# A change to a kernel

A Trainium2 kernel in raw Bass. Each change is traced through the code before it is run; then its result is given, and at the end why.

## The inputs

From the reference program:

~~~python
D_MODEL = 2048
BATCH = 1
SEQ = 256
DEPTH = 1
HY_WIDTH = D_MODEL // 2
HY_ORDER = 2
FILT_EMB = 33
FILT_BANDS = (FILT_EMB - 1) // 2
FILT_HIDDEN = 64
MIN_DECAY = math.log(1e-2) / 1.5
MAX_DECAY = math.log(1e-2) / 0.3
SG_CHUNK = 128
SG_GROUPS = 8
SG_WIDTH = D_MODEL // 2
SG_HEAD_DIM = SG_WIDTH // SG_GROUPS
N_HY_COLS = 3 * HY_WIDTH
N_SG_COLS = 2 * SG_WIDTH
N_GATE_COLS = 2 * D_MODEL
N_IN = N_HY_COLS + N_SG_COLS + N_GATE_COLS
N_EXPERT_GROUPS = 4
EXPERTS_PER_GROUP = 4
N_EXPERTS = N_EXPERT_GROUPS * EXPERTS_PER_GROUP
TOP_K_INNER = 2
D_EXPERT = D_MODEL // 4
EPS = 1e-6
kernel_name = 'hybrid_hyena_sgu_hmoe_encoder'
~~~

The reference program's inputs, by name, type and shape:

~~~text
x: float32 [1, 256, 2048]
g_mix: float32 [1, 2048]
w_in: float32 [1, 2048, 9216]
b_in: float32 [1, 9216]
conv_w: float32 [1, 3, 3072]
conv_b: float32 [1, 3072]
filt_w1: float32 [1, 33, 64]
filt_b1: float32 [1, 64]
filt_w2: float32 [1, 64, 64]
filt_b2: float32 [1, 64]
filt_w3: float32 [1, 64, 4096]
filt_freq: float32 [1, 64]
hy_skip: float32 [1, 2, 1024]
sg_ln_g: float32 [1, 1024]
sg_ln_b: float32 [1, 1024]
sg_w: float32 [1, 8, 128, 128]
sg_b: float32 [1, 8, 128]
w_hy_out: float32 [1, 1024, 2048]
w_sg_out: float32 [1, 1024, 2048]
w_out: float32 [1, 2048, 2048]
g_ffn: float32 [1, 2048]
w_rg: float32 [1, 2048, 4]
b_rg: float32 [1, 4]
w_re: float32 [1, 4, 2048, 4]
b_re: float32 [1, 4, 4]
w_gate: float32 [1, 16, 2048, 512]
w_up: float32 [1, 16, 2048, 512]
w_down: float32 [1, 16, 512, 2048]
g_final: float32 [2048]
~~~

## The kernel

This version passes the check below. Parts that the changes do not touch are left out, as marked.

~~~python
import math
from contextlib import ExitStack
import concourse.bass as bass
from concourse import mybir
F32 = mybir.dt.float32
F32R = mybir.dt.float32r
I32 = mybir.dt.int32
ACT = mybir.ActivationFunctionType
ALU = mybir.AluOpType
AX = mybir.AxisListType.X
P = 128
L = 256
TB = L // P
D = 2048
KD = D // P
W = D // 2
CT = W // P
N = 512
# ... lines 19 to 23 left out
GROUPS, PER = 4, 4
FE = D // 4
CAP = 128
EPS = 1e-6
UK = 2
RAW, SPLIT = 8, 4
# ... lines 30 to 35 stand in the diff
def static_le(value, bound):
    return isinstance(value, int) and value <= bound
def build(nc, x, w_in, w_hy_out, w_sg_out, w_out, w_gate, w_up, w_down, b_in, filt_w3, hy_skip,
          ln_g, ln_b, g_ffn, g_final, b_router,
# ... lines 40 to 42 left out
    with ctx:
        def sb(name, shape, dt=F32):
            return ctx.enter_context(nc.sbuf_tensor(name, shape, dt))
        def sem(name):
            return ctx.enter_context(nc.semaphore(name))
        def region(name, words, *layouts):
            made = []
            for layout in layouts:
                with ExitStack() as sub:
                    made.append([sub.enter_context(nc.sbuf_tensor(n, s, d)) for n, s, d in layout])
# ... lines 53 to 57 left out
        feat_hi = sb("feat_hi", [P, KD * L], F32R)
        feat_lo = sb("feat_lo", [P, KD * L], F32R)
        mid_hi = sb("mid_hi", [P, CT * L], F32R)
        mid_lo = sb("mid_lo", [P, CT * L], F32R)
        wide = sb("wide", [P, TB * D])
        ident = sb("ident", [P, P])
        before = sb("before", [P, P])
        ones = sb("ones", [P, P])
        slots = sb("slots", [P, CAP])
# ... lines 67 to 74 left out
        wr = sb("wr", [P, KD, 20])
        brt = sb("brt", [P, TB, 20])
        stat = sb("stat", [P, 64])
        var = sb("var", [P, 4, TB])
        rstd = sb("rstd", [P, 4, TB])
        minus_half = sb("minus_half", [P, TB])
        (x_tok,), (prod_y, k_resp), (zt, zpad), (x2_tok,) = region(
# ... lines 82 to 84 left out
            [("zt", [P, TB, N], F32), ("zpad", [P, 4, L + 2], F32)],
            [("x2_tok", [P, TB, D], F32)])
        (z_all, v_tok), (_, yhy_hi, yhy_lo), (gf_row, h_t), moe = region(
            "region_z", 4 * CT * L,
# ... lines 89 to 99 stand in the diff
             ("hp_skip", [1, N], F32)],
            [("lng", [P, W], F32), ("lnb", [P, W], F32), ("sgw", [P, 8, P], F32)],
            [("filt_a", [P, L], F32), ("filt_b", [P, L], F32), ("filt_c", [P, L], F32), ("w1s", [EMB, HID], F32),
             ("w2s", [HID, P], F32), ("zp", [EMB, L], F32)],
            [("gl_row", [P, D], F32)])
        filt_a, filt_b, filt_c, w1s, w2s, zp = filt_mem
        vt = z_all[:, 0]
# ... lines 107 to 116 stand in the diff
        rounds = sb("rounds", [P, 1], I32)
        bank = ctx.enter_context(nc.psum_tensor("bank", [P, 8, N], F32))
        ld = [sem(f"weights_loaded_{i}") for i in range(RAW)]
        hi_done, lo_done, unit_done = sem("hi_done"), sem("lo_done"), sem("unit_done")
        bias_in = [sem("bias_in_0"), sem("bias_in_1")]
# ... lines 122 to 130 stand in the diff
            "xr_lo", "xr_t", "y_out", "y_ready", "yg_hi", "yg_lo", "yhy_hi_s", "yhy_lo_s", "ysg", "ysg_hi", "ysg_lo",
            "ysg_t", "z_t", "zpad_ready", "zt_ready")}
        class Order:
            def __init__(self, eng, s):
                self.eng, self.s, self.base, self.k = eng, s, 0, 0
            def link(self, ins):
                ins.then_inc(self.s, 1)
                self.k += 1
                self.eng.wait_ge(self.s, self.base + self.k)
            def enter(self, base):
                self.base, self.k = base, 0
        feat_hi_k = feat_hi[:].rearrange("p (k t) -> p k t", k=KD)
        feat_lo_k = feat_lo[:].rearrange("p (k t) -> p k t", k=KD)
        mid_hi_k = mid_hi[:].rearrange("p (k t) -> p k t", k=CT)
# ... lines 145 to 152 stand in the diff
        vt_c = vt.rearrange("p (c t) -> p c t", c=CT)
        z_flat = z_all[:].rearrange("p r n -> p (r n)")
        def pair(c):
# ... lines 156 to 158 left out
        def _(sp):
            def load(idx8, u, src):
                n = 8 * idx8 + u - RAW + 1
                if not static_le(n, 0):
                    sp.wait_ge(lo_done, n)
                sp.dma_start(raw[:, u % RAW], src).then_inc(ld[u % RAW], 16)
            def rows(w):
# ... lines 166 to 169 left out
            def bias_chunk(k, col):
                sp.dma_start(bias[:, k], b_in[0:1, bass.ds(col, N)].partition_broadcast(P)).then_inc(bias_in[k], 16)
# ... lines 172 to 195 left out
            sp.wait_ge(S["ot_ready"], 5)
            for b in range(TB):
                sp.dma_start(x2_tok[:, b], x[0, b * P:(b + 1) * P]).then_inc(S["x_again"], 16)
# ... lines 199 to 201 left out
            def expert(i8, pos, e, kinds):
                for kind in kinds:
                    if kind in "gu":
                        w = (w_gate if kind == "g" else w_up)[0]
                        for u in range(8):
                            src = w[bass.ds(e, 1), u * UK * P:(u + 1) * UK * P, :].rearrange(
# ... lines 208 to 218 left out
            def group(i8, g):
                pos = expert(i8, 0, g * PER, "gu")
                for e in range(1, PER):
                    pos = expert(i8, pos, g * PER + e, "gu")
                    pos = expert(i8, pos, g * PER + e - 1, "d")
                assert expert(i8, pos, g * PER + PER - 1, "d") == 96
# ... lines 225 to 241 left out
                pool.tensor_tensor(rstd[:, n], var[:, n], minus_half[:], ALU.pow).then_inc(S["rstd_ready"], 1)
        @block.scalar
        def _(act):
# ... lines 245 to 251 left out
            def splits(i8, lo_, hi_, hooks={}):
                for u in range(lo_, hi_):
                    split_hi(i8, u)
                    for f in hooks.get(u, ()):
                        f()
# ... lines 257 to 323 left out
            def h3_load(o, h):
# ... lines 325 to 330 left out
                act.dma_start(hp_skip[:], hy_skip[0, bass.ds(o, 1), h * N:(h + 1) * N]).then_inc(S[f"h3_in_{h}"], 16)
# ... lines 332 to 337 left out
            def k_evac(s):
                act.wait_ge(S["k_mm"], s + 1)
                for q in range(2):
                    ins = nc.scalar.activation(k_resp[:, 2 * q:2 * q + 2], bank[:, 4 + 2 * q:6 + 2 * q], ACT.Copy)
                ins.then_inc(S["k_ready"], 1)
            def sigmoid(n):
                act.wait_ge(S["biased"], n + 5)
                nc.scalar.activation(sig[:], sig[:], ACT.Sigmoid).then_inc(S["sig_ready"], 1)
            def next_h3(s, o, h):
                act.wait_ge(S["hsd_ready"], s + 1)
                h3_load(o, h)
            h3_load(0, 0)
            with act.Fori(0, 2) as o:
# ... lines 351 to 357 left out
                act.wait_ge(S["hsd_ready"], 2 * o + 2)
                h3_load(1, 0)
            act.wait_ge(S["ot_ready"], 5)
            nc.scalar.activation(yhy_hi[:], vt, ACT.Copy).then_inc(S["yhy_hi_s"], 1)
            with act.Fori(0, 2) as o:
                splits(D8 + 3 * o, 0, 24, {
# ... lines 364 to 366 left out
            act.dma_start(gf_row[:], g_ffn.partition_broadcast(P)).then_inc(S["gf_in"], 16)
            act.wait_ge(S["h3_in_0"], 192)
            act.dma_start(gl_row[:], g_final.partition_broadcast(P)).then_inc(S["gl_in"], 16)
# ... lines 370 to 429 stand in the diff
                                     accum_out=stat[:, 20 + b:21 + b]).then_inc(S["sumsq3"], 1)
        @block.vector
        def _(dve):
            order = Order(dve, S["dve_order"])
            link = order.link
            V = nc.vector
            def splits(i8, lo_, hi_, hooks={}):
                for u in range(lo_, hi_):
                    dve.wait_ge(hi_done, 8 * i8 + u + 1)
                    V.tensor_tensor(w_lo[:, u % SPLIT], raw[:, u % RAW], w_hi[:, u % SPLIT],
                                    ALU.subtract).then_inc(lo_done, 1)
                    for f in hooks.get(u, ()):
                        f()
            def mean_square(n, src):
                V.tensor_scalar(var[:, n], src, 1.0 / D, EPS, ALU.mult, ALU.add).then_inc(S["var_ready"], 1)
            dve.wait_ge(S["sumsq"], TB)
            mean_square(0, stat[:, 0:2])
            for q in range(KD // 2):
                for j in range(2):
                    k = 2 * q + j
                    dve.wait_ge(S["xr_hi"], 2 * q + 2)
                    V.scalar_tensor_tensor(feat_lo_k[:, k], bank[:, 4 + q % 4, j * L:(j + 1) * L], g_mix[:, k:k + 1],
                                           feat_hi_k[:, k], ALU.mult, ALU.subtract).then_inc(S["xr_lo"], 1)
# ... lines 453 to 464 left out
            V.tensor_scalar(a2[:, 1], a2[:, 0], fvec[:, 3:4], None, ALU.mult).then_inc(S["a2_ready"], 1)
            def sg_add(c, par):
                dve.wait_ge(unit_done, 8 * (A8 + c) + 8)
                dve.wait_ge(bias_in[par], 16 * (c // 2 + 1))
                for b in range(TB):
                    ins = V.tensor_tensor(wide_t[:, b, c * N:(c + 1) * N], pair(par)[:, b], bias[:, par], ALU.add)
                ins.then_inc(S["biased"], 1)
# ... lines 472 to 474 left out
            def layer_norm():
                dve.wait_ge(S["gelu_done"], 4)
# ... lines 477 to 488 left out
                    V.tensor_tensor(v, v, lnb[:], ALU.add).then_inc(S["ln_done"], 1)
# ... lines 490 to 533 left out
            dve.sem_inc(S["ot_ready"], 1)
            dve.sem_inc(S["merged_ready"], 1)
            def h_evac(s, o, h):
                dve.wait_ge(S["filt_mm"], s + 1)
                dve.wait_ge(S[f"h3_in_{h}"], 64 * o + 64)
                link(V.tensor_tensor(prod_y[:, 0:2], bank[:, 4:6], dec[:], ALU.mult))
                link(V.tensor_tensor(prod_y[0:1, 0], prod_y[0:1, 0], hp_skip[:], ALU.add))
                V.tensor_tensor(prod_y[:, 2:4], bank[:, 6:8], dec[:], ALU.mult).then_inc(S["hsd_ready"], 1)
# ... lines 542 to 559 left out
            def gate_add(n, par, turn):
                dve.wait_ge(bias_in[par], 16 * (turn + 3))
                for b in range(TB):
                    ins = V.tensor_tensor(sig[:, b], bank[:, b], bias[:, par], ALU.add)
                ins.then_inc(S["biased"], 1)
            def merge(n, chunk, add):
                dve.wait_ge(S["sig_ready"], n + 1)
                dst = wide_t[:, :, bass.ds(chunk * N, N)]
                if add:
                    link(V.tensor_tensor(sig[:], bank[:, 2:4], sig[:], ALU.mult))
                    V.tensor_tensor(dst, dst, sig[:], ALU.add).then_inc(S["merged_ready"], 1)
                else:
                    V.tensor_tensor(dst, bank[:, 2:4], sig[:], ALU.mult).then_inc(S["merged_ready"], 1)
            def gate_done(i8, u):
                dve.wait_ge(unit_done, 8 * i8 + u)
            def turn(i8, n0, t0, o, add, extra):
                hooks = {}
# ... lines 577 to 593 left out
            k0 = order.base + order.k
# ... lines 595 to 607 left out
            V.tensor_tensor(yhy_lo[:], vt, yhy_hi[:], ALU.subtract).then_inc(S["yhy_lo_s"], 1)
            k0 = order.base + order.k
            per = 2
            with dve.Fori(0, 2) as o:
                order.enter(k0 + per * o)
                turn(D8 + 3 * o, 4 + 2 * o, 2 + o, o, True, {})
                assert order.k == per, order.k
            order.enter(k0 + 2 * per)
            for q in range(KD // 2):
                dve.wait_ge(S["m_hi"], q + 1)
                V.tensor_tensor(feat_lo[:, q * N:(q + 1) * N], bank[:, 4 + q % 4], feat_hi[:, q * N:(q + 1) * N],
# ... lines 619 to 647 stand in the diff
                return v.unsqueeze(2).to_broadcast([P, TB, 4])
            mg, m1, m2 = stat[:, 24:26], stat[:, 26:28], stat[:, 28:30]
            tie = stat[:, 30:32]
            def first_max(dst, vals, m):
                link(V.tensor_reduce(m, vals, AX, ALU.max))
                link(V.tensor_tensor(dst, vals, bc4(m), ALU.is_equal))
# ... lines 654 to 659 stand in the diff
            link(V.tensor_tensor(oh[:, 0], lg, bc4(mg), ALU.subtract))
            dve.sem_inc(S["r_log"], 1)
            dve.sem_inc(S["oh_ready"], 1)
            sel = lesel[:].rearrange("p b (g e) -> p b g e", g=GROUPS)
            for b in range(TB):
                link(V.tensor_tensor(sel[:, b], le[:, b], G1[:, b].unsqueeze(2).to_broadcast([P, 4, 4]), ALU.mult))
            link(V.tensor_reduce(le1, sel.rearrange("p b g e -> p b e g"), AX, ALU.add))
            first_max(E1, le1, m1)
            link(V.scalar_tensor_tensor(le2, E1, -3.0e38, le1, ALU.mult, ALU.add))
# ... lines 669 to 674 stand in the diff
            dve.wait_ge(S["r_exp2"], 1)
            t2, w1_, w2_ = stat[:, 16:18], stat[:, 34:36], stat[:, 36:38]
            link(V.tensor_scalar(w1_, t2, 1.0, None, ALU.add))
            link(V.tensor_tensor(w1_, w1_, psel, ALU.mult))
            link(V.reciprocal(w1_, w1_))
            link(V.tensor_tensor(w2_, w1_, t2, ALU.mult))
# ... lines 681 to 759 stand in the diff
            mean_square(3, stat[:, 20:22])
            dve.wait_ge(S["rstd_ready"], 4)
            for b in range(TB):
                V.scalar_tensor_tensor(wide_t[:, b], x2_tok[:, b], rstd[:, 3, b:b + 1], gl_row[:],
                                       ALU.mult, ALU.mult).then_inc(S["y_out"], 1)
        @block.tensor
        def _(pe):
            mm = nc.tensor.matmul
            def gemm(i8, u0, n, lhs, acc, hooks={}, rows=TB, start=True, stop=True, k0=0, kend=None):
                hi, lo = lhs
                for u in range(n):
                    pe.wait_ge(lo_done, 8 * i8 + u0 + u + 1)
                    s = (u0 + u) % SPLIT
                    for j in range(UK):
                        k = k0 + UK * u + j
                        first, last_k = start and u == 0 and j == 0, stop and u == n - 1 and j == UK - 1
                        for b in range(rows):
                            cols = slice(b * P, (b + 1) * P)
                            mm(acc[b], hi[:, k, cols], w_hi[:, s, j], start=first, stop=False)
                            mm(acc[b], hi[:, k, cols], w_lo[:, s, j], start=False, stop=False)
                            last = mm(acc[b], lo[:, k, cols], w_hi[:, s, j], start=False, stop=last_k)
                    last.then_inc(unit_done, 1)
                    for f in hooks.get(u0 + u, ()):
                        f()
                return last
            def acc(p):
                return [bank[:, 2 * p], bank[:, 2 * p + 1]]
            feat = (feat_hi_k, feat_lo_k)
# ... lines 788 to 792 left out
            for q in range(KD // 2):
                if q >= 4:
                    pe.wait_ge(S["xr_lo"], 2 * (q - 4) + 2)
                for j in range(2):
                    for b in range(TB):
                        k = 2 * q + j
                        last = nc.tensor.transpose(bank[:, 4 + q % 4, j * L + b * P:j * L + (b + 1) * P],
                                                   wide_t[:, b, k * P:(k + 1) * P], ident[:])
                last.then_inc(S["xr_t"], 1)
            pe.wait_ge(S["xr_lo"], KD)
            pe.wait_ge(S["filt_in"], 48)
            mm(bank[0:HID, 4, 0:L], w1s[:], zp[:], start=True, stop=True).then_inc(S["f_mm"], 1)
# ... lines 805 to 862 left out
            def transform(rhs_c, rhs_s):
                for f in range(4):
                    rhs = rhs_c if f < 2 else rhs_s
                    for b in range(TB):
                        last = mm(bank[:, 4 + f], dft_f[:, b, f * P:(f + 1) * P], rhs[b], start=b == 0, stop=b == TB - 1)
                return last
            def response(s):
                pe.wait_ge(S["hsd_ready"], s + 1)
                pe.wait_ge(S["tables_in"], 32)
                transform([prod_y[:, 0], prod_y[:, 1]], [prod_y[:, 2], prod_y[:, 3]]).then_inc(S["k_mm"], 1)
            def spectrum(s, h):
                pe.wait_ge(S["k_ready"], s + 1)
                v = [v_tok[:, b, h * N:(h + 1) * N] for b in range(TB)]
                transform(v, v).then_inc(S["u_mm"], 1)
            def inverse(s):
                pe.wait_ge(S["y_ready"], s + 1)
                for j in range(4):
                    for f in range(4):
                        last = mm(bank[:, 4 + j // 2, (j % 2) * L:(j % 2 + 1) * L], prod_y[:, f, j * P:(j + 1) * P],
                                  dft_i[:, f], start=f == 0, stop=f == 3)
                last.then_inc(S["inv_mm"], 1)
            def turn(i8, n0, o, proj, hooks):
                pe.wait_ge(S["biased"], n0 + 4)
                gemm(i8, 0, 8, feat, acc(0), hooks)
                pe.wait_ge(S["merged_ready"], n0 + 1)
# ... lines 888 to 890 left out
                pe.wait_ge(S["merged_ready"], n0 + 2)
# ... lines 892 to 906 left out
            with pe.Fori(0, 2) as o:
                turn(D8 + 3 * o, 4 + 2 * o, o, yhy, {})
            pe.wait_ge(S["merged_ready"], 9)
            for q in range(KD // 2):
                if q >= 4:
                    pe.wait_ge(S["m_lo"], q - 3)
                for j in range(2):
                    for b in range(TB):
                        k = 2 * q + j
                        last = nc.tensor.transpose(bank[:, 4 + q % 4, j * L + b * P:j * L + (b + 1) * P],
# ... lines 917 to 1016 stand in the diff
    t = np.linspace(0.0, 1.0, L, dtype=f32)[:, None]
    bands = np.linspace(1e-4, (EMB - 1) // 2 - 1, (EMB - 1) // 2, dtype=f32)
    w = (f32(2.0 * math.pi / L) * np.arange(L, dtype=f32))[:, None]
# ... lines 1020 to 1036 left out
def kernel(**inputs):
# ... lines 1038 to 1041 left out
    def cols(v, order=None):
# ... lines 1043 to 1073 left out
~~~

## The check

Each version is built for the chip and then run in the instruction-level simulator with its race detector on. The run must end, and the outputs must be finite and agree with the reference within bounds. A version can fail by a data race, a semaphore race, a deadlock, NaN or inf, wrong values, a read of memory that it has not written, or a refusal by the build. The simulator fills memory that was never written with NaN and refuses most reads of bytes that still belong to an earlier tile.

## Change 1, to the kernel above

~~~diff
--- before.py
+++ after.py
@@ -30,6 +30,7 @@
 MAGIC = 1.5 * 2.0 ** 23
 PI_HI = 6.28125
 PI_LO = 2.0 * math.pi - PI_HI
+GATHER_AT, GATHER_BANK = [81, 84, 87, 90], [3, 0, 1, 3]
 GATE_AT = [0] + [16 + 24 * e for e in range(PER - 1)]
 DOWN_AT = [32 + 24 * e for e in range(PER - 1)] + [88]
 A8, B8, C8, D8, E8, M8 = 0, 4, 10, 16, 22, 26
@@ -89,11 +90,11 @@
             [("z_all", [P, 3, CT * L], F32), ("v_tok", [P, TB, W], F32)],
             [("skip_v", [P, CT * L], F32), ("yhy_hi", [P, CT * L], F32R), ("yhy_lo", [P, CT * L], F32R)],
             [("gf_row", [P, D], F32), ("h_t", [P, KD, L], F32)],
-            [("sil", [P, N], F32), ("prod", [P, N], F32), ("perm", [P, TB, CAP], F32R),
-             ("perm_f", [P, TB, CAP], F32), ("perm_t", [P, TB * CAP], F32R), ("skip_m", [P, L], F32),
+            [("sil", [P, N], F32), ("prod", [P, N], F32), ("perm", [P, TB, CAP], F32),
+             ("perm_t", [P, TB * CAP], F32R), ("skip_m", [P, 2 * L], F32),
              ("y_hi", [P, D], F32R), ("y_lo", [P, D], F32R),
              ("act_hi", [P, 2, N], F32R), ("act_lo", [P, 2, N], F32R)])
-        sil, prod, perm, perm_f, perm_t, _, y_hi, y_lo, act_hi, act_lo = moe
+        sil, prod, perm, perm_t, _, y_hi, y_lo, act_hi, act_lo = moe
         (dft_f, dft_i, dec, w3s, hp_skip), (lng, lnb, sgw), filt_mem, (gl_row,) = region(
             "region_t", 8 * N,
             [("dft_f", [P, TB, N], F32), ("dft_i", [P, 4, L], F32), ("dec", [P, TB, N], F32), ("w3s", [P, N], F32),
@@ -107,10 +108,8 @@
         a2 = sb("a2", [P, 2, L])
         sig = sb("sig", [P, TB, N])
         oh = sb("oh", [P, 12, TB, 4])
-        posi = sb("posi", [P, 8, TB])
+        posi = sb("posi", [P, 9, TB])
         comb = sb("comb", [P, TB, 4])
-        comb_hi = sb("comb_hi", [P, TB, 4], F32R)
-        comb_lo = sb("comb_lo", [P, TB, 4], F32R)
         combg = sb("combg", [P, 4])
         lesel = sb("lesel", [P, TB, 16])
         logits = sb("logits", [P, TB, 20])
@@ -122,9 +121,9 @@
         S = {n: sem(n) for n in (
             "a2_ready", "act_hi_s", "act_lo_s", "act_order", "act_t", "biased", "comb_mm", "combg_s", "consts_in",
             "conv_done", "dve_order", "f_arg", "f_mm", "f_sin", "filt_in", "filt_mm", "ga_hi", "ga_lo", "ga_mm",
-            "gelu_done", "gf_in", "gl_in", "h3_in_0", "h3_in_1", "h_ev_act", "h_ev_dve", "h_hi_s", "h_lo_s", "h_ready", "h_tr",
-            "half_in", "hsd_ready", "inv_mm", "k_mm", "k_ready", "ln_done", "m_hi", "m_lo", "m_t", "merged_ready",
-            "mix_done", "moe_done", "oh_ready", "ot_ready", "out_done", "perm_r", "perm_ready", "perm_t_s",
+            "gelu_done", "gf_in", "gl_in", "h3_in_0", "h3_in_1", "h_ev_act", "h_ev_dve", "h_ready", "h_tr",
+            "h_norm", "half_in", "hsd_ready", "inv_mm", "k_mm", "k_ready", "ln_done", "m_hi", "m_lo", "m_t", "merged_ready",
+            "mix_done", "moe_done", "oh_ready", "ot_ready", "out_done", "perm_ready", "perm_t_s",
             "perm_tr", "pos_mm", "prod_done", "r_exp", "r_exp2", "r_log", "r_m12", "r_mm", "route_ready",
             "rstd_ready", "sc_add", "sc_mm", "sg_in", "sig_ready", "silu_done", "sumsq", "sumsq2", "sumsq3",
             "tables_in", "u_mm", "v_t", "var_ready", "vtok_ready", "x_again", "x_in", "x_mid", "xr", "xr_hi",
@@ -145,8 +144,6 @@
         mid_lo_k = mid_lo[:].rearrange("p (k t) -> p k t", k=CT)
         yhy_hi_k = yhy_hi[:].rearrange("p (k t) -> p k t", k=CT)
         yhy_lo_k = yhy_lo[:].rearrange("p (k t) -> p k t", k=CT)
-        h_hi = feat_hi[:].rearrange("p (b d) -> p b d", b=TB)
-        h_lo = feat_lo[:].rearrange("p (b d) -> p b d", b=TB)
         xg_hi = mid_hi[:].rearrange("p (k s) -> p k s", k=KD)
         xg_lo = mid_lo[:].rearrange("p (k s) -> p k s", k=KD)
         wide_t = wide[:].rearrange("p (b d) -> p b d", b=TB)
@@ -370,60 +367,83 @@
             for q in range(KD // 2):
                 act.wait_ge(S["m_t"], q + 1)
                 nc.scalar.activation(feat_hi[:, q * N:(q + 1) * N], bank[:, 4 + q % 4], ACT.Copy).then_inc(S["m_hi"], 1)
-            splits(E8, 0, 8)
-            with act.Fori(1, 4) as c:
-                splits(E8 + c, 0, 8)
-            act.wait_ge(S["x_mid"], 4)
+            def square(c):
+                act.wait_ge(S["x_mid"], c + 1)
+                for b in range(TB):
+                    nc.scalar.activation(sig[:, b], x2_tok[:, b, c * N:(c + 1) * N], ACT.Square,
+                                         accum_out=stat[:, 48 + 4 * b + c:49 + 4 * b + c]).then_inc(S["sumsq2"], 1)
+            def h_evac(c):
+                act.wait_ge(S["h_tr"], c + 1)
+                nc.scalar.activation(h_t[:, 4 * c:4 * c + 2].rearrange("p k t -> p (k t)"), bank[:, 4],
+                                     ACT.Copy).then_inc(S["h_ev_act"], 1)
+            hooks = {}
+            for c in range(3):
+                hooks[8 * c + 12] = [lambda c=c: square(c)]
+                hooks[8 * c + 15] = [lambda c=c: h_evac(c)]
+            splits(E8, 0, 32, hooks)
+            square(3)
+            h_evac(3)
+            act.wait_ge(S["rstd_ready"], 3)
+            act.wait_ge(S["h_tr"], 4)
             for b in range(TB):
-                nc.scalar.activation(wide_t[:, b], x2_tok[:, b], ACT.Square,
-                                     accum_out=stat[:, 4 + b:5 + b]).then_inc(S["sumsq2"], 1)
-            for b in range(TB):
-                act.wait_ge(S["h_ready"], b + 1)
-                nc.scalar.activation(h_hi[:, b], wide_t[:, b], ACT.Copy).then_inc(S["h_hi_s"], 1)
-            for q in range(0, KD // 2, 2):
-                act.wait_ge(S["h_tr"], q + 1)
-                nc.scalar.activation(h_t[:, 2 * q:2 * q + 2].rearrange("p k t -> p (k t)"), bank[:, 4 + q % 4],
-                                     ACT.Copy).then_inc(S["h_ev_act"], 1)
+                nc.scalar.activation(wide_t[:, b], wide_t[:, b], ACT.Copy,
+                                     scale=rstd[:, 2, b:b + 1]).then_inc(S["h_norm"], 1)
+            nc.scalar.activation(perm_t[:, 0:P], ident[:], ACT.Copy, scale=0.0)
+            nc.scalar.activation(perm_t[:, P:2 * P], ident[:], ACT.Copy, scale=0.0).then_inc(S["perm_t_s"], 1)
             act.wait_ge(S["r_log"], 1)
             nc.scalar.activation(oh[:, 1], oh[:, 0], ACT.Exp).then_inc(S["r_exp"], 1)
             act.wait_ge(S["r_m12"], 1)
             nc.scalar.activation(stat[:, 16:18], stat[:, 14:16], ACT.Exp).then_inc(S["r_exp2"], 1)
-            def group(i8, i, g):
-                act.wait_ge(S["perm_ready"], i + 1)
-                nc.scalar.activation(perm[:], perm_f[:], ACT.Copy).then_inc(S["perm_r"], 1)
-                act.wait_ge(S["perm_tr"], i + 1)
-                nc.scalar.activation(perm_t[:], bank[:, 3, 0:L], ACT.Copy).then_inc(S["perm_t_s"], 1)
-                for q in range(4):
-                    act.wait_ge(S["ga_mm"], 4 * i + q + 1)
-                    nc.scalar.activation(mid_hi[:, q * N:(q + 1) * N], bank[:, 4 + q], ACT.Copy).then_inc(S["ga_hi"], 1)
+            def gather_evac(n, q, src):
+                act.wait_ge(S["ga_mm"], 4 * n + q + 1)
+                nc.scalar.activation(mid_hi[:, q * N:(q + 1) * N], bank[:, src], ACT.Copy).then_inc(S["ga_hi"], 1)
+            def y_evac(q):
+                nc.scalar.activation(y_hi[:, q * N:(q + 1) * N], bank[:, 4 + q], ACT.Copy).then_inc(S["yg_hi"], 1)
+            for q in range(4):
+                gather_evac(0, q, 4 + q)
+            y_evac(0)
+            y_evac(1)
+            def group(i8, i):
+                def y_evac_last(q):
+                    act.wait_ge(unit_done, 8 * i8 + (2 * q - 6))
+                    y_evac(q)
+                def y_evac_here(q):
+                    act.wait_ge(unit_done, 8 * i8 + (90 + 2 * q))
+                    y_evac(q)
+                def perm_evac():
+                    act.wait_ge(S["perm_tr"], i + 1)
+                    act.wait_ge(S["sc_mm"], 8 * i + 8)
+                    nc.scalar.activation(perm_t[:], bank[:, 3, 0:L], ACT.Copy).then_inc(S["perm_t_s"], 1)
                 def silu(e):
                     act.wait_ge(unit_done, 8 * i8 + GATE_AT[e] + 8)
                     if e:
                         act.wait_ge(S["prod_done"], PER * i + e)
+                    else:
+                        act.wait_ge(S["ga_lo"], 4 * i + 4)
                     nc.scalar.activation(sil[:], bank[:, 0], ACT.Silu).then_inc(S["silu_done"], 1)
                 def act_split_hi(e):
                     act.wait_ge(S["act_t"], PER * i + e + 1)
                     if e >= 2:
                         act.wait_ge(unit_done, 8 * i8 + DOWN_AT[e - 2] + 8)
                     nc.scalar.activation(act_hi[:, e % 2], bank[:, 2], ACT.Copy).then_inc(S["act_hi_s"], 1)
-                splits(i8, 0, 16, {11: [lambda: silu(0)]})
+                hooks = {1: [lambda: y_evac_last(2)], 3: [lambda: y_evac_last(3)], 11: [lambda: silu(0)],
+                         15: [perm_evac], 93: [lambda: y_evac_here(0)], 95: [lambda: y_evac_here(1)]}
                 for e in range(1, PER):
-                    p = 16 + 24 * (e - 1)
-                    hooks = {p + 11: [lambda e=e: act_split_hi(e - 1), lambda e=e: silu(e)]}
-                    if e == PER - 1:
-                        hooks[p + 23] = [lambda e=e: act_split_hi(e)]
-                    splits(i8, p, p + 24, hooks)
-                splits(i8, 88, 96)
+                    hooks[GATE_AT[e] + 11] = [lambda e=e: act_split_hi(e - 1), lambda e=e: silu(e)]
+                hooks[87] = [lambda: act_split_hi(PER - 1)]
                 for q in range(4):
-                    act.wait_ge(unit_done, 8 * i8 + 96)
-                    nc.scalar.activation(y_hi[:, q * N:(q + 1) * N], bank[:, 4 + q], ACT.Copy).then_inc(S["yg_hi"], 1)
+                    hooks.setdefault(GATHER_AT[q] + 4, []).append(lambda q=q: gather_evac(i + 1, q, GATHER_BANK[q]))
+                splits(i8, 0, 96, hooks)
             with act.Fori(0, GROUPS) as g:
-                group(M8 + 12 * g, g, g)
+                group(M8 + 12 * g, g)
             act.wait_ge(S["route_ready"], 1)
             more = act.value_load(rounds[0:1, 0:1], min_val=0, max_val=1)
             with act.If(more != 0):
                 with act.Fori(0, GROUPS) as g:
-                    group(M8 + 12 * GROUPS + 12 * g, GROUPS + g, g)
+                    group(M8 + 12 * GROUPS + 12 * g, GROUPS + g)
+            act.wait_ge(unit_done, more * (96 * GROUPS) + (8 * M8 + 96 * GROUPS))
+            y_evac(2)
+            y_evac(3)
             act.wait_ge(S["moe_done"], 1)
             for b in range(TB):
                 nc.scalar.activation(wide_t[:, b], x2_tok[:, b], ACT.Square,
@@ -619,29 +639,37 @@
                                 ALU.subtract).then_inc(S["m_lo"], 1)
             def residual(c):
                 dve.wait_ge(unit_done, 8 * (E8 + c) + 8)
-                if isinstance(c, int) and c == 0:
+                if c == 0:
                     dve.wait_ge(S["x_again"], 16 * TB)
-                dst = x2_tok[:, :, bass.ds(c * N, N)]
-                V.tensor_tensor(dst, bank[:, 0:2], dst, ALU.add).then_inc(S["x_mid"], 1)
-            splits(E8, 0, 8)
-            residual(0)
-            with dve.Fori(1, 4) as c:
-                splits(E8 + c, 0, 8)
-                residual(c)
-            dve.wait_ge(S["sumsq2"], TB)
+                    dve.wait_ge(S["gf_in"], 16)
+                cols = slice(c * N, (c + 1) * N)
+                dst = x2_tok[:, :, cols]
+                V.tensor_tensor(dst, bank[:, 2 * (c % 2):2 * (c % 2) + 2], dst, ALU.add).then_inc(S["x_mid"], 1)
+                dve.wait_ge(S["x_mid"], c + 1)
+                for b in range(TB):
+                    ins = V.tensor_tensor(wide_t[:, b, cols], x2_tok[:, b, cols], gf_row[:, cols], ALU.mult)
+                ins.then_inc(S["h_ready"], 1)
+            def h_evac(c):
+                dve.wait_ge(S["h_tr"], c + 1)
+                V.tensor_copy(h_t[:, 4 * c + 2:4 * c + 4].rearrange("p k t -> p (k t)"), bank[:, 5]
+                              ).then_inc(S["h_ev_dve"], 1)
+            hooks = {}
+            for c in range(3):
+                hooks[8 * c + 11] = [lambda c=c: residual(c)]
+                hooks[8 * c + 15] = [lambda c=c: h_evac(c)]
+            splits(E8, 0, 32, hooks)
+            residual(3)
+            h_evac(3)
+            dve.wait_ge(S["sumsq2"], 4 * TB)
+            link(V.tensor_reduce(stat[:, 4:6], stat[:, 48:56].rearrange("p (b c) -> p b c", b=TB), AX, ALU.add))
             mean_square(2, stat[:, 4:6])
+            link(V.memset(posi[:, 8], -1.0))
             dve.wait_ge(S["rstd_ready"], 3)
-            dve.wait_ge(S["gf_in"], 16)
+            dve.wait_ge(S["r_mm"], 1)
             for b in range(TB):
-                V.scalar_tensor_tensor(wide_t[:, b], x2_tok[:, b], rstd[:, 2, b:b + 1], gf_row[:],
-                                       ALU.mult, ALU.mult).then_inc(S["h_ready"], 1)
-            for q in range(1, KD // 2, 2):
-                dve.wait_ge(S["h_tr"], q + 1)
-                V.tensor_copy(h_t[:, 2 * q:2 * q + 2].rearrange("p k t -> p (k t)"), bank[:, 4 + q % 4]
-                              ).then_inc(S["h_ev_dve"], 1)
-            dve.wait_ge(S["r_mm"], TB)
-            for b in range(TB):
-                link(V.tensor_tensor(logits[:, b], bank[:, 2 + b, 0:20], brt[:, b], ALU.add))
+                ins = V.scalar_tensor_tensor(logits[:, b], bank[:, 6 + b, 0:20], rstd[:, 2, b:b + 1], brt[:, b],
+                                             ALU.mult, ALU.add)
+            link(ins)
             lg = logits[:, :, 0:4]
             le = logits[:, :, 4:20].rearrange("p b (g e) -> p b g e", g=GROUPS)
             def bc4(v):
@@ -654,6 +682,11 @@
                 link(V.tensor_tensor(dst, dst, rank[:], ALU.mult))
                 link(V.tensor_reduce(tie, dst, AX, ALU.max))
                 link(V.tensor_tensor(dst, dst, bc4(tie), ALU.is_equal))
+            def make_perm(i):
+                pv = posi[:, bass.ds(i, 1), :].rearrange("p i b -> p (i b)")
+                for b in range(TB):
+                    ins = V.tensor_scalar(perm[:, b], slots[:], pv[:, b:b + 1], None, ALU.is_equal)
+                ins.then_inc(S["perm_ready"], 1)
             G1 = oh[:, 2]
             E1, E2, le1, le2 = oh[:, 3], oh[:, 4], oh[:, 5], oh[:, 6]
             first_max(G1, lg, mg)
@@ -669,6 +702,18 @@
             first_max(E2, le2, m2)
             link(V.tensor_tensor(stat[:, 14:16], m2, m1, ALU.subtract))
             dve.sem_inc(S["r_m12"], 1)
+            dve.wait_ge(S["pos_mm"], 1)
+            pos = oh[:, 8]
+            for b in range(TB):
+                link(V.scalar_tensor_tensor(pos[:, b], bank[:, 2 + b, 32:36], 1.0, G1[:, b], ALU.add, ALU.mult))
+            for r in range(2):
+                for b in range(TB):
+                    link(V.tensor_scalar(posi[:, 4 * r:4 * r + 4, b], pos[:, b], 1.0 + CAP * r, None, ALU.subtract))
+            make_perm(0)
+            link(V.tensor_copy(oh[:, 9, 0], bank[:, 2, 64:68]))
+            link(V.tensor_reduce(stat[:, 40:41], oh[:, 9, 0], AX, ALU.max))
+            link(V.tensor_scalar(stat[:, 41:42], stat[:, 40:41], CAP + 0.5, None, ALU.is_gt))
+            link(V.tensor_copy(rounds[:], stat[:, 41:42]))
             dve.wait_ge(S["r_exp"], 1)
             psel = stat[:, 32:34]
             link(V.tensor_reduce(psel, oh[:, 1], AX, ALU.add))
@@ -681,79 +726,70 @@
             link(V.tensor_tensor(comb[:], E1, bc4(w1_), ALU.mult))
             link(V.tensor_tensor(oh[:, 7], E2, bc4(w2_), ALU.mult))
             link(V.tensor_tensor(comb[:], comb[:], oh[:, 7], ALU.add))
-            link(V.tensor_copy(comb_hi[:], comb[:]))
-            link(V.tensor_tensor(comb_lo[:], comb[:], comb_hi[:], ALU.subtract))
-            dve.wait_ge(S["pos_mm"], 1)
-            pos = oh[:, 8]
-            for b in range(TB):
-                link(V.scalar_tensor_tensor(pos[:, b], bank[:, 2 + b, 32:36], 1.0, G1[:, b], ALU.add, ALU.mult))
-            for r in range(2):
-                for b in range(TB):
-                    link(V.tensor_scalar(posi[:, 4 * r:4 * r + 4, b], pos[:, b], 1.0 + CAP * r, None, ALU.subtract))
-            link(V.tensor_copy(oh[:, 9, 0], bank[:, 2, 64:68]))
-            link(V.tensor_reduce(stat[:, 40:41], oh[:, 9, 0], AX, ALU.max))
-            link(V.tensor_scalar(stat[:, 41:42], stat[:, 40:41], CAP + 0.5, None, ALU.is_gt))
-            link(V.tensor_copy(rounds[:], stat[:, 41:42]))
             dve.sem_inc(S["route_ready"], 1)
-            for b in range(TB):
-                dve.wait_ge(S["h_hi_s"], b + 1)
-                V.tensor_tensor(h_lo[:, b], wide_t[:, b], h_hi[:, b], ALU.subtract).then_inc(S["h_lo_s"], 1)
-            def make_perm(i):
-                pv = posi[:, bass.ds(i, 1), :].rearrange("p i b -> p (i b)")
-                for b in range(TB):
-                    ins = V.tensor_scalar(perm_f[:, b], slots[:], pv[:, b:b + 1], None, ALU.is_equal)
-                    if b == 0:
-                        link(ins)
-                ins.then_inc(S["perm_ready"], 1)
-            def group(i8, i, g):
-                make_perm(i)
-                dve.wait_ge(S["comb_mm"], i + 1)
+            def gather_evac(n, q, src):
+                dve.wait_ge(S["ga_hi"], 4 * n + q + 1)
+                V.tensor_tensor(mid_lo[:, q * N:(q + 1) * N], bank[:, src], mid_hi[:, q * N:(q + 1) * N],
+                                ALU.subtract).then_inc(S["ga_lo"], 1)
+            def y_evac(n, q):
+                dve.wait_ge(S["yg_hi"], 4 * n + q + 1)
+                V.tensor_tensor(y_lo[:, q * N:(q + 1) * N], bank[:, 4 + q], y_hi[:, q * N:(q + 1) * N],
+                                ALU.subtract).then_inc(S["yg_lo"], 1)
+            def scatter_add(n, s, src):
+                dve.wait_ge(S["sc_mm"], 8 * n + s + 1)
+                dst = x2_tok[:, s % 2, (s // 2) * N:(s // 2 + 1) * N]
+                V.tensor_tensor(dst, bank[:, src], dst, ALU.add).then_inc(S["sc_add"], 1)
+            def combg_copy(n):
+                dve.wait_ge(S["comb_mm"], n + 1)
+                if not static_le(n, 0):
+                    dve.wait_ge(S["prod_done"], PER * n)
                 V.tensor_copy(combg[:], bank[:, 2, 0:4]).then_inc(S["combg_s"], 1)
-                for q in range(4):
-                    dve.wait_ge(S["ga_hi"], 4 * i + q + 1)
-                    V.tensor_tensor(mid_lo[:, q * N:(q + 1) * N], bank[:, 4 + q], mid_hi[:, q * N:(q + 1) * N],
-                                    ALU.subtract).then_inc(S["ga_lo"], 1)
-                dve.wait_ge(S["combg_s"], i + 1)
+            for q in range(4):
+                gather_evac(0, q, 4 + q)
+            combg_copy(0)
+            y_evac(0, 0)
+            y_evac(0, 1)
+            def group(i8, i):
                 def product(e):
                     dve.wait_ge(S["silu_done"], PER * i + e + 1)
                     dve.wait_ge(unit_done, 8 * i8 + GATE_AT[e] + 16)
                     if e:
                         dve.wait_ge(S["act_t"], PER * i + e)
+                    else:
+                        dve.wait_ge(S["combg_s"], i + 1)
                     V.scalar_tensor_tensor(prod[:], bank[:, 1], combg[:, e:e + 1], sil[:],
                                            ALU.mult, ALU.mult).then_inc(S["prod_done"], 1)
                 def act_split_lo(e):
                     dve.wait_ge(S["act_hi_s"], PER * i + e + 1)
                     V.tensor_tensor(act_lo[:, e % 2], bank[:, 2], act_hi[:, e % 2],
                                     ALU.subtract).then_inc(S["act_lo_s"], 1)
-                splits(i8, 0, 16)
+                def next_perm():
+                    dve.wait_ge(S["perm_tr"], i + 1)
+                    make_perm(i + 1)
+                hooks = {1: [lambda: y_evac(i, 2)], 3: [lambda: y_evac(i, 3)], 60: [next_perm],
+                         84: [lambda: combg_copy(i + 1)], 93: [lambda: y_evac(i + 1, 0)], 95: [lambda: y_evac(i + 1, 1)]}
+                for e in range(PER):
+                    hooks.setdefault(GATE_AT[e] + 19, []).append(lambda e=e: product(e))
                 for e in range(1, PER):
-                    p = 16 + 24 * (e - 1)
-                    hooks = {p + 3: [lambda e=e: product(e - 1)], p + 11: [lambda e=e: act_split_lo(e - 1)]}
-                    if e == PER - 1:
-                        hooks[p + 19] = [lambda e=e: product(e)]
-                        hooks[p + 23] = [lambda e=e: act_split_lo(e)]
-                    splits(i8, p, p + 24, hooks)
-                splits(i8, 88, 96)
+                    hooks.setdefault(GATE_AT[e] + 11, []).append(lambda e=e: act_split_lo(e - 1))
+                hooks[87] = [lambda: act_split_lo(PER - 1)]
                 for q in range(4):
-                    dve.wait_ge(S["yg_hi"], 4 * i + q + 1)
-                    V.tensor_tensor(y_lo[:, q * N:(q + 1) * N], bank[:, 4 + q], y_hi[:, q * N:(q + 1) * N],
-                                    ALU.subtract).then_inc(S["yg_lo"], 1)
+                    hooks.setdefault(GATHER_AT[q] + 4, []).append(lambda q=q: gather_evac(i + 1, q, GATHER_BANK[q]))
                 for s in range(8):
-                    b, q = s // 4, s % 4
-                    dve.wait_ge(S["sc_mm"], 8 * i + s + 1)
-                    dst = x2_tok[:, b, q * N:(q + 1) * N]
-                    V.tensor_tensor(dst, bank[:, s % 4], dst, ALU.add).then_inc(S["sc_add"], 1)
-                dve.wait_ge(S["sc_add"], 8 * i + 8)
-            k0 = order.base + order.k
+                    hooks.setdefault(s + 5, []).append(lambda s=s: scatter_add(i, s, 2 + s % 2))
+                splits(i8, 0, 96, hooks)
             with dve.Fori(0, GROUPS) as g:
-                order.enter(k0 + g)
-                group(M8 + 12 * g, g, g)
-                assert order.k == 1
+                group(M8 + 12 * g, g)
             more = dve.value_load(rounds[0:1, 0:1], min_val=0, max_val=1)
             with dve.If(more != 0):
                 with dve.Fori(0, GROUPS) as g:
-                    order.enter(k0 + GROUPS + g)
-                    group(M8 + 12 * GROUPS + 12 * g, GROUPS + g, g)
+                    group(M8 + 12 * GROUPS + 12 * g, GROUPS + g)
+            n = more * GROUPS + GROUPS
+            y_evac(n, 2)
+            y_evac(n, 3)
+            for s in range(8):
+                scatter_add(n, s, s % 4)
+            dve.wait_ge(S["sc_add"], 8 * n + 8)
             dve.wait_ge(S["gl_in"], 16)
             dve.sem_inc(S["moe_done"], 1)
             dve.wait_ge(S["sumsq3"], TB)
@@ -917,100 +953,141 @@
                                                    wide_t[:, b, k * P:(k + 1) * P], ident[:])
                 last.then_inc(S["m_t"], 1)
             pe.wait_ge(S["m_lo"], KD // 2)
-            gemm(E8, 0, 8, feat, acc(0))
-            with pe.Fori(1, 4) as c:
-                pe.wait_ge(S["x_mid"], c)
-                gemm(E8 + c, 0, 8, feat, acc(0))
-            pe.wait_ge(S["h_ready"], TB)
-            for q in range(KD // 2):
-                if q >= 4:
-                    pe.wait_ge(S["h_ev_dve" if q % 2 else "h_ev_act"], (q - 4) // 2 + 1)
-                for j in range(2):
+            def h_transpose(c):
+                pe.wait_ge(S["h_ready"], c + 1)
+                if c:
+                    pe.wait_ge(S["h_ev_act"], c)
+                    pe.wait_ge(S["h_ev_dve"], c)
+                for j in range(4):
                     for b in range(TB):
-                        k = 2 * q + j
-                        last = nc.tensor.transpose(bank[:, 4 + q % 4, j * L + b * P:j * L + (b + 1) * P],
+                        k = 4 * c + j
+                        last = nc.tensor.transpose(bank[:, 4 + j // 2, (j % 2) * L + b * P:(j % 2) * L + (b + 1) * P],
                                                    wide_t[:, b, k * P:(k + 1) * P], ident[:])
                 last.then_inc(S["h_tr"], 1)
-            pe.wait_ge(S["h_ev_act"], KD // 4)
-            pe.wait_ge(S["h_ev_dve"], KD // 4)
-            for b in range(TB):
-                for k in range(KD):
-                    last = mm(bank[:, 2 + b, 0:20], h_t[:, k, b * P:(b + 1) * P], wr[:, k], start=k == 0, stop=k == KD - 1)
-                last.then_inc(S["r_mm"], 1)
+            def router(c):
+                pe.wait_ge(S["h_ev_act"], c + 1)
+                pe.wait_ge(S["h_ev_dve"], c + 1)
+                for b in range(TB):
+                    for k in range(4 * c, 4 * c + 4):
+                        last = mm(bank[:, 6 + b, 0:20], h_t[:, k, b * P:(b + 1) * P], wr[:, k],
+                                  start=k == 0, stop=k == KD - 1)
+                return last
+            hooks = {}
+            for c in range(3):
+                hooks[8 * c + 12] = [lambda c=c: h_transpose(c)]
+                if c < 2:
+                    hooks[8 * c + 17] = [lambda c=c: router(c)]
+            for c in range(4):
+                if c >= 2:
+                    pe.wait_ge(S["x_mid"], c - 1)
+                gemm(E8, 8 * c, 8, feat, acc(c % 2), hooks)
+            router(2)
+            h_transpose(3)
+            router(3).then_inc(S["r_mm"], 1)
             pe.wait_ge(S["oh_ready"], 1)
             mm(bank[:, 2, 32:36], before[:], oh[:, 2, 0], start=True, stop=True)
             mm(bank[:, 3, 32:36], ones[:], oh[:, 2, 0], start=True, stop=False)
             mm(bank[:, 3, 32:36], before[:], oh[:, 2, 1], start=False, stop=True)
             mm(bank[:, 2, 64:68], ones[:], oh[:, 2, 0], start=True, stop=False)
             mm(bank[:, 2, 64:68], ones[:], oh[:, 2, 1], start=False, stop=True).then_inc(S["pos_mm"], 1)
+            def gather(n, q, dst):
+                for kk in range(4):
+                    k = 4 * q + kk
+                    for b in range(TB):
+                        last = mm(bank[:, dst, kk * CAP:(kk + 1) * CAP], wide_t[:, b, k * P:(k + 1) * P], perm[:, b],
+                                  start=b == 0, stop=b == TB - 1)
+                last.then_inc(S["ga_mm"], 1)
+            def comb_gather(n):
+                pe.wait_ge(S["perm_ready"], n + 1)
+                for b in range(TB):
+                    last = mm(bank[:, 2, 0:4], perm[:, b], comb[:, b], start=b == 0, stop=b == TB - 1)
+                last.then_inc(S["comb_mm"], 1)
+            def scatter(s, dst):
+                b, q = s % 2, s // 2
+                mm(bank[:, dst], perm_t[:, b * P:(b + 1) * P], y_hi[:, q * N:(q + 1) * N], start=True, stop=False)
+                mm(bank[:, dst], perm_t[:, b * P:(b + 1) * P], y_lo[:, q * N:(q + 1) * N], start=False,
+                   stop=True).then_inc(S["sc_mm"], 1)
+            pe.wait_ge(S["perm_ready"], 1)
+            pe.wait_ge(S["h_norm"], TB)
+            for q in range(4):
+                gather(0, q, 4 + q)
             pe.wait_ge(S["route_ready"], 1)
-            pe.wait_ge(S["h_lo_s"], TB)
-            def group(i8, i, g):
-                pe.wait_ge(S["perm_ready"], i + 1)
-                for b in range(TB):
-                    last = nc.tensor.transpose(bank[:, 3, b * P:(b + 1) * P], perm_f[:, b], ident[:])
-                last.then_inc(S["perm_tr"], 1)
-                pe.wait_ge(S["perm_r"], i + 1)
-                for b in range(TB):
-                    mm(bank[:, 2, 0:4], perm[:, b], comb_hi[:, b], start=b == 0, stop=False)
-                    last = mm(bank[:, 2, 0:4], perm[:, b], comb_lo[:, b], start=False, stop=b == TB - 1)
-                last.then_inc(S["comb_mm"], 1)
-                for q in range(4):
-                    for kk in range(4):
-                        k = 4 * q + kk
-                        dst = bank[:, 4 + q, kk * CAP:(kk + 1) * CAP]
-                        for b in range(TB):
-                            mm(dst, h_hi[:, b, k * P:(k + 1) * P], perm[:, b], start=b == 0, stop=False)
-                            last = mm(dst, h_lo[:, b, k * P:(k + 1) * P], perm[:, b], start=False, stop=b == TB - 1)
-                    last.then_inc(S["ga_mm"], 1)
-                pe.wait_ge(S["ga_lo"], 4 * i + 4)
-                pe.wait_ge(S["combg_s"], i + 1)
+            comb_gather(0)
+            def group(i8, i):
                 def gate(e):
                     if e:
                         pe.wait_ge(S["silu_done"], PER * i + e)
-                    gemm(i8, GATE_AT[e], 8, (xg_hi, xg_lo), [bank[:, 0]], rows=1)
+                    gemm(i8, GATE_AT[e], 8, (xg_hi, xg_lo), [bank[:, 0]], hooks, rows=1)
                 def up(e):
                     if e:
                         pe.wait_ge(S["prod_done"], PER * i + e)
-                    gemm(i8, GATE_AT[e] + 8, 8, (xg_hi, xg_lo), [bank[:, 1]], rows=1)
+                    gemm(i8, GATE_AT[e] + 8, 8, (xg_hi, xg_lo), [bank[:, 1]], hooks, rows=1)
                 def act_transpose(e):
                     pe.wait_ge(S["prod_done"], PER * i + e + 1)
                     if e:
                         pe.wait_ge(S["act_lo_s"], PER * i + e)
+                    else:
+                        pe.wait_ge(S["sc_add"], 8 * i + 8)
+                    if e == PER - 1:
+                        pe.wait_ge(S["combg_s"], i + 2)
                     for k in range(4):
                         last = nc.tensor.transpose(bank[:, 2, k * P:(k + 1) * P], prod[:, k * P:(k + 1) * P], ident[:])
                     last.then_inc(S["act_t"], 1)
-                def down(e, hooks={}):
+                def down(e):
                     pe.wait_ge(S["act_lo_s"], PER * i + e + 1)
                     for c in range(4):
                         gemm(i8, DOWN_AT[e] + 2 * c, 2,
                              (act_hi[:, e % 2].rearrange("p (k s) -> p k s", k=4),
                               act_lo[:, e % 2].rearrange("p (k s) -> p k s", k=4)),
                              [bank[:, 4 + c]], hooks, rows=1, start=e == 0, stop=e == PER - 1)
+                def scatter_last(s):
+                    if s % 2 == 0:
+                        pe.wait_ge(S["yg_lo"], 4 * i + s // 2 + 1)
+                    if s >= 2:
+                        pe.wait_ge(S["sc_add"], 8 * i + s - 1)
+                    scatter(s, 2 + s % 2)
+                def perm_transpose():
+                    pe.wait_ge(S["sc_add"], 8 * i + 8)
+                    for b in range(TB):
+                        last = nc.tensor.transpose(bank[:, 3, b * P:(b + 1) * P], perm[:, b], ident[:])
+                    last.then_inc(S["perm_tr"], 1)
+                def comb_next():
+                    pe.wait_ge(S["act_lo_s"], PER * i + PER - 1)
+                    comb_gather(i + 1)
+                def gather_next(q):
+                    pe.wait_ge(*((S["perm_t_s"], i + 2), (S["silu_done"], PER * i + PER),
+                                 (S["prod_done"], PER * i + PER), (S["ga_lo"], 4 * i + 5))[q])
+                    gather(i + 1, q, GATHER_BANK[q])
+                hooks = {s + 1: [lambda s=s: scatter_last(s)] for s in range(8)}
+                hooks[12] = [perm_transpose]
+                hooks[79] = [comb_next]
+                hooks[85] = [lambda: act_transpose(PER - 1)]
+                for q in range(4):
+                    hooks[GATHER_AT[q]] = [lambda q=q: gather_next(q)]
+                pe.wait_ge(S["ga_lo"], 4 * i + 4)
                 gate(0)
                 up(0)
                 for e in range(1, PER):
                     gate(e)
                     act_transpose(e - 1)
                     up(e)
-                    down(e - 1, {DOWN_AT[e - 1] + 5: [lambda e=e: act_transpose(e)]} if e == PER - 1 else {})
+                    down(e - 1)
                 down(PER - 1)
-                pe.wait_ge(S["perm_t_s"], i + 1)
-                pe.wait_ge(S["yg_lo"], 4 * i + 4)
-                for s in range(8):
-                    b, q = s // 4, s % 4
-                    if s >= 4:
-                        pe.wait_ge(S["sc_add"], 8 * i + s - 3)
-                    mm(bank[:, s % 4], perm_t[:, b * P:(b + 1) * P], y_hi[:, q * N:(q + 1) * N], start=True, stop=False)
-                    mm(bank[:, s % 4], perm_t[:, b * P:(b + 1) * P], y_lo[:, q * N:(q + 1) * N], start=False,
-                       stop=True).then_inc(S["sc_mm"], 1)
-                pe.wait_ge(S["sc_add"], 8 * i + 8)
+            pe.wait_ge(S["perm_t_s"], 1)
+            pe.wait_ge(S["combg_s"], 1)
             with pe.Fori(0, GROUPS) as g:
-                group(M8 + 12 * g, g, g)
+                group(M8 + 12 * g, g)
             more = pe.value_load(rounds[0:1, 0:1], min_val=0, max_val=1)
             with pe.If(more != 0):
                 with pe.Fori(0, GROUPS) as g:
-                    group(M8 + 12 * GROUPS + 12 * g, GROUPS + g, g)
+                    group(M8 + 12 * GROUPS + 12 * g, GROUPS + g)
+            n = more * GROUPS + GROUPS
+            for s in range(8):
+                if s % 2 == 0:
+                    pe.wait_ge(S["yg_lo"], 4 * n + s // 2 + 1)
+                if s >= 4:
+                    pe.wait_ge(S["sc_add"], 8 * n + s - 3)
+                scatter(s, s % 4)
 def tables():
     import numpy as np
     f32 = np.float32
~~~

### Trace

1. The hunks in order.
 - Constants: `GATHER_AT=[81,84,87,90]`, `GATHER_BANK=[3,0,1,3]`.
 - Region_z: `perm` becomes F32, `perm_f` goes, `skip_m` doubles.
 - `posi` gains row 8; `comb_hi`/`comb_lo` and `h_hi`/`h_lo` go. Semaphores `h_hi_s`, `h_lo_s`, `perm_r` go; `h_norm` arrives.
 - Scalar: squares into `sig`, h evacuation within the E splits, in-place scaling of `wide_t`, zeroed `perm_t`, gathers and y evacuations one group ahead or late.
 - Vector: residual by bank pair, early `make_perm`, scatter adds moved into the next group, a tail.
 - Tensor: E GEMM alternates banks 0-1 and 2-3; transposes use 4-5; router uses 6-7; scatter of group i-1 runs in group i.

2. Space: 512+512+256+256+512+2048+2048+1024+1024 = 8192 words, equal to `4 * CT * L`. `perm` (1024-1280) and `perm_t` (1280-1536) lie on `gf_row` (0-2048); `y_hi`/`y_lo` (2048-6144) lie exactly on `h_t`. The last `gf_row` read is in `residual(3)`; the zeroing of `perm_t` follows `act.wait_ge(S["rstd_ready"], 3)`, which descends from it. `perm` is written on vector later, behind its linked waits, which cover that read. `y_hi` is first written after `ga_mm` 4, behind the router's last read of `h_t`.

3. E phase, c=0. Vector at u=11 waits for unit count 8, adds banks 0-1, waits on its own `x_mid`, and writes the `wide_t` chunk. Old `wide_t` was read by the `m_t` transposes, which reach vector through `m_hi`. Tensor at unit 12 waits `h_ready` 1, Scalar at 15 waits `h_tr` 1, and tensor's router at 17 waits both evacuations. Units 13 to 17 need only earlier splits, so no cycle appears. c=2 reuses banks 0-1 after `x_mid` 1, c=3 banks 2-3 after `x_mid` 2. After unit 31, `router(2)` waits for evacuation 3 at hook 31, fed by `h_tr` 3 at unit 28. All close.

4. Does the router sum survive interruption? Banks 6 and 7 receive only it between `start=k == 0` and k=15. The Trainium skill's PSUM page says a starting matmul clears bits of its own bank only, and the others go to 0-5. It survives.

5. `sig` as scratch: eight writes on one queue, each pair after an `x_mid` that comes after later `hi_done` counts. Its last earlier readers are on vector, before `x_mid`. Accumulators fill stat 48-55; vector waits for `sumsq2` 8 and reduces in (b c) order, matching `48 + 4 * b + c`. The reduction is linked before `mean_square`.

6. Values: `wide_t` holds x·g; logits take `rstd` as the scalar afterwards, which is equal algebra. Scaling of `wide_t` waits `h_tr` 4, and gather waits `h_norm` 2. F32 `wide_t` against F32 `perm`, and `perm` against F32 `comb`, are consistent operands. F32R `perm_t`, `y_hi`, `y_lo` are written as F32R by scalar or vector.

7. Prologue: banks 4-7 hold gather 0; `y_evac` copies these finite values as a dummy y, and `perm_t` is zero, so scatter 0 adds zero. `perm_t_s` is 1 and tensor waits for 1. `comb_gather(0)` follows `route_ready`, after vector read the positions in banks 2 and 3.

8. Group i=0. Scatter s follows unit s+1 into bank 2+s%2; s=2 waits `sc_add` 1, given at vector hook 5. Vector split 5 needs no unit past 1. s=7 at unit 8 waits 6, from hook 10. `yg_lo` for q=2 and q=3 comes at hooks 1 and 3, before units 5 and 7 ask. `perm_transpose` at 12 waits `sc_add` 8 from hook 12. `perm_evac` at 15 waits `sc_mm` 8, then makes `perm_t_s` 2. No cycle.

9. Is `perm` rewritten too early? `next_perm` at 60 waits `perm_tr` i+1; gather i and comb i were issued earlier on tensor, whose matmuls complete in order. Index i+1 reaches 8 at most, and `posi[:, 8]` is set to -1. With `more` 0, row 4 gives slots outside round one, which are only gathered and never scattered.

10. Tail of a group. Unit 79: comb into bank 2 after `act_lo_s` 3 (vector 75). Product 3 at 83, `combg_copy` at 84 behind `prod_done` 4, then the transpose at unit 85 behind `combg_s` 2. Gather q=0 goes to bank 3 after `perm_t_s` 2; q=1 to bank 0 after silu 4; q=2 to bank 1 after product 4; q=3 to bank 3 after `ga_lo` 5, given at hook 85. `mid_hi` is overwritten from hook 85, behind `ga_mm`, so the last up unit 79 is finished. `down(3)` at 88 waits `act_lo_s` 4 from hook 87.

11. Could `silu(0)` of the next group overwrite `sil` under product 3, since it has no `prod_done` wait? `act.wait_ge(S["ga_lo"], 4 * i + 4)` comes from vector after that product. `prod` is protected by unit count 16. Product 1 now sits at 35 and waits for count 32, with `silu(1)` at 27; this holds.

12. y: hook 93 waits count 90 (units 88, 89), hook 95 count 92; the next group waits -2 and 0, that is 94 and 96 of the previous one. `yg_hi` runs 4n+q+1 throughout. Banks 4-7 are rewritten at unit 32, after the `yg_lo` waits. Middle trip i=2: `perm_t` is group 1's until `sc_mm` 24, then group 2's.

13. Final scatter, n=4 or 8: bank 0 after `yg_lo` 4n+1 (hook 93, behind evacuations 88 and 91); banks 2 and 3 after 4n+2 (hook 95, behind 94). `moe_done` follows all adds, so `wide_t` is free for the last squares.

14. One remaining question: prologue `y_evac(0)` on scalar reads bank 4, and no wait orders it after vector's `gather_evac(0, 0)` read. Group 0's evacuations of banks 6 and 7 are similar. The PSUM page counts overlapping reads as collisions on silicon. Here bytes are only read; scalar must first evacuate banks 5, 6 and 7, each waiting on slow F32 gathers. Vector may lag through its linked routing operations, so no line fully closes it; overlap would need vector's routing to outlast four gathers.

15. Single-engine increments feed every changed semaphore, so no semaphore race appears. The riskiest write, early reuse of bank 3, closes with `perm_t_s` i+2 and `ga_lo` 4i+5. The forecast is a pass, with the read-read overlap of step 14 as the main doubt.

Verdict before the run: it passes the check (chance of passing: 75 in 100).

### Result

The version failed with a data race.

~~~text
PsumBankConflict: PSUM bank conflict (core 0): Activation READ(bank) and the earlier DVE READ(bank) both use PSUM bank 4, partitions 0-31, and nothing orders them: the earlier instruction is DVE instruction #485 and engine Activation is only synchronized with DVE instructions through #472.
Prior Instruction I-5459 : DVE TensorTensor wait:S[ga_hi]>=1 out=[dt.float32r@mid_lo_set:[[2048, 128], [1, 512]]] in=[dt.float32@bank_set+2048:[[4096, 128], [1, 512]], dt.float32r@mid_hi_set:[[2048, 128], [1, 512]]] op=AluOpType.subtract  update:S[ga_lo]++1
Current Instruction I-2947 : ACT Activation out=[dt.float32r@y_hi_set:[[2048, 128], [1, 512]]] in=[dt.float32@bank_set+2048:[[4096, 128], [1, 512]], 0, 1, 0] func=ActivationFunctionType.Copy  update:S[yg_hi]++1
~~~

## Trying a fix

Step 14 found this: Activation I-2947 is the prologue's `y_evac(0)`, DVE I-5459 (#485) is `gather_evac(0, 0)`, and Activation knows DVE only through #472. One `ga_lo` wait for 4 orders bank 4, and also banks 5, 6 and 7, the last two read in group 0.

~~~diff
--- before.py
+++ after.py
@@ -402,4 +402,5 @@
             for q in range(4):
                 gather_evac(0, q, 4 + q)
+            act.wait_ge(S["ga_lo"], 4)
             y_evac(0)
             y_evac(1)
~~~

The wait places all four prologue subtractions before every dummy y copy. Vector reaches `ga_lo` 4 needing only `ga_hi` 4 and earlier scalar results, all issued before the wait, so no cycle forms. Later groups reach banks 4 to 7 through `yg_lo` and new matmuls, and their gathers through `ga_lo`. No space or count changes. The main risk is a second fault in the group loops, which the run stopped short of. Chance of passing: 82 in 100.

The patched version passed the check.

The pass confirms that the added wait closes the reported conflict and that no second fault stopped the check; it was not run on a chip. It cures the fault, giving up a possible overlap of the dummy y copies, and of Scalar's first splits of group 0 among them, with Vector's subtractions. No other printed place needs mending. "needing only `ga_hi` 4 and earlier scalar results" is false: Vector also waits for tensor's `r_mm` and `pos_mm`. Tensor raises both before the gathers that Scalar has already waited for, so there is still no cycle.

## Why change 1 failed

The rule comes from the message: two engines may not both use one PSUM bank in the same partitions unless something orders them, reads included. The old kernel read y after `unit_done` 96, behind the tensor queue's wait for `ga_lo`.

On a chip, the Trainium skill's PSUM page measured overlapping ScalarE and VectorE reads of one bank and quadrant as an error with wrong data. Whether these two overlap in time is not run.

The trace in hindsight. Step 14 found the exact pair, "reads bank 4, and no wait orders it after vector's `gather_evac(0, 0)` read", and then let it go: "overlap would need vector's routing to outlast four gathers". That swapped an ordering question for a guess at durations. The check asks whether a chain of waits exists, and step 14 had already said that "no line fully closes it". Its remark "Here bytes are only read" was no defence either, because the same step cited read against read as a collision.

Listing Scalar's waits before `y_evac(0)` would have settled it: `ga_mm` comes from the tensor queue, whose gathers precede its wait for `route_ready`, while Vector's subtract follows `dve.sem_inc(S["route_ready"], 1)`.

Step 15 then ranked a missing order as a doubt beneath a pass. Step 14's note on banks 6 and 7 was right, and the patched version covers them with the same wait. Of the deciding steps, 10 and 12 hold.

To carry over. When an evacuation is moved into a prologue so that a PSUM bank is read by a second engine, look for a wait on the first engine's read of that bank. Reads of one bank by two engines in the same partitions, with no chain of waits from one to the other, count as a conflict, however long the work between them seems.
